# Forward pass of stacked attention and MLP layers over 256 tokens

A Trainium2 kernel in Tile, and a series of changes to it. Each change is traced through the code, then its result is given.

The kernel keeps the residual `x` in SBUF as eight channel blocks of 256 tokens and splits activations and weights into high and low F32R parts, which `mm3` multiplies as three accumulated matmuls into PSUM. `Weights` streams the weight items through a ring of `raw` tiles on the `nc.sync` queue and splits them on ScalarE and VectorE. `attend` pipelines attention units through scores, maximum, exponential, normalisation, transpose and evacuation, while `fill` steps background generators that carry projections and other independent work. `Stats` squares `x` and sums the squares by matmul to obtain the normalisation factors. Tile generates the semaphores and hands out slots per tag, and the kernel enters `tc.manual_schedule()`, so the order in which the code writes the instructions matters.

## The inputs

The reference program's inputs, by name, type and shape:

~~~text
x: float32 [1, 256, 1024]
mix_norm_g: float32 [2, 1024]
mlp_norm_g: float32 [2, 1024]
even_w_in: float32 [1, 1024, 2268]
even_cmp_pe: float32 [1, 2, 32, 64]
even_cmp_w1: float32 [1, 2, 2048, 256]
even_cmp_w2: float32 [1, 2, 256, 64]
even_w_out: float32 [1, 1024, 1024]
odd_w_in: float32 [1, 1024, 3072]
odd_lambda: float32 [1, 4, 64]
odd_subln_g: float32 [1, 128]
odd_w_out: float32 [1, 1024, 1024]
mlp_w_up: float32 [2, 1024, 4096]
mlp_w_down: float32 [2, 4096, 1024]
final_norm_g: float32 [1024]
c_2: float32 [1, 1024]
rel_bias_2: float32 [32, 16]
w_mod_2: float32 [2, 1024, 6144]
b_mod_2: float32 [2, 6144]
norm_mix_2: float32 [2, 1024]
norm_mlp_2: float32 [2, 1024]
w_pool_2: float32 [1, 4, 256, 256]
pool_scale_2: float32 [1, 1024]
w_qkv_2: float32 [1, 1024, 3072]
w_o_2: float32 [1, 1024, 1024]
w_up_2: float32 [2, 1024, 4096]
w_down_2: float32 [2, 4096, 1024]
norm_final_2: float32 [1024]
~~~

## The kernel

This version passes the check below. Parts that the changes do not touch are left out, as marked.

~~~python
import math
from collections import deque
from contextlib import ExitStack
import concourse.bass as bass
import concourse.tile as tile
from concourse import mybir
from concourse._compat import with_exitstack
F32 = mybir.dt.float32
F32R = mybir.dt.float32r
BF16 = mybir.dt.bfloat16
I32 = mybir.dt.int32
AF = mybir.ActivationFunctionType
ALU = mybir.AluOpType
AX = mybir.AxisListType
D = 1024
T = 256
NK = 8
EPS = 1e-6
NEG = -1e30
LAMBDA_INIT = 0.8 - 0.6 * math.exp(-0.3)
C0_W = 476
K_ID, K_C, K_S, K_CM, K_M2, K_BM, K_SUM = 0, 128, 256, 384, 414, 798, 806
K_END = 838
V_MIX0, V_MIX1, V_MLP0, V_MLP1, V_FIN, V_MIX0B, V_MIX1B, V_MLP0B, V_MLP1B, V_PS, V_FINB = range(11)
PIECE, PIECE_ATT, RAW_RING, WP_RING = 1024, 512, 4, 3
AHEAD = 2
SUMS_AT, ROWS_AT, HID_AT, HOOK_AT = 9, 3, 10, 8
PREP0 = 11.42
PREP1 = 1.97
PREP2 = 7.51
TURN = ((1.46, 6.0), (0.0, 6.25), (0.0, 3.2))
OFF_RING = (("w1", 0, 0), ("w1", 0, 1), ("w1", 1, 0))
VEC_EVAC = ((), (0,), (0,))
ORDER0 = (("c", 0), ("c", 1), ("c", 3), ("c", 2), ("w1", 0), ("w1", 1), ("c", 4))
FILL0 = (0.0, 0.33, 5.4, 0.0)
CMP_WAIT = 1.02
QA_P = "am"
QB_P = "tm"
QI_P = "aa"
CMP_P = "tmpmam"
SCC_P = "am"
CPS_P = "ap"
ADD_QI = "GV"
ADD_QB = "GV"
ADD_QA = "GV"
ADD_D = "GG"
NSA_V = (6, 7, 9, 10, 11)
DSA_G = (2, 3, 4, 6, 7)
F_TOPK = 4.04
F_L0 = (3, (17, 0.3, 0.05), (22, 0.0, 0.74), (99, 0.0, 1.3))
F_DIFF = (2, (5, 1.4, 2.5), (15, 0.3, 0.6), (99, 0.6, 0.6))
TURN1 = (8.5, 1.64)
SUBLN_LAG = 2
F_MOBA = (2, (8, 0.48, 2.56), (16, 0.6, 0.6), (99, 0.6, 0.6))
class Background:
    def __init__(self):
        self.q = []
    def add(self, gen, front=False):
        e = [gen, 0.0]
        self.q.insert(0 if front else len(self.q), e)
        return e
    def elapse(self, us):
        for e in self.q:
            e[1] -= us
    def step(self):
        e = next((e for e in self.q if e[1] <= 0), None)
        if e is None:
# ... lines 68 to 80 left out
        return v
    def fill(self, us):
        while us > 0 and any(e[1] <= 0 for e in self.q):
            us -= self.step()
    def finish(self, e=None):
        while self.q if e is None else any(o is e for o in self.q):
            self.step()
@with_exitstack
def two_blocks_kernel(ctx: ExitStack, tc: tile.TileContext, A, out):
    nc = tc.nc
    ctx.enter_context(tc.manual_schedule())
    pool = lambda name, bufs, **k: ctx.enter_context(tc.tile_pool(name=name, bufs=bufs, **k))
# ... lines 93 to 99 left out
    PS = bass.MemoryType.PSUM
# ... lines 101 to 105 left out
    PP = dict(t=tp_p, p=pv_p, m=mm_p, a=acc_p)
    V, S, G, PE = nc.vector, nc.scalar, nc.gpsimd, nc.tensor
    bg = Background()
    fill = bg.fill
    def act(o, i, func=AF.Copy, **k):
        S.activation(o, i, func, **k)
    def tt(o, a, b, op, eng=None):
        (eng or V).tensor_tensor(o, a, b, op=op)
    def stt(o, a, s, b, op0, op1, **k):
        V.scalar_tensor_tensor(o, a, s, b, op0=op0, op1=op1, **k)
    def ts(o, a, s0, s1, op0, op1=None):
        if op1 is None:
            V.tensor_scalar(o, a, s0, None, op0=op0)
        else:
            V.tensor_scalar(o, a, s0, s1, op0=op0, op1=op1)
    def w2k(dt=F32, n=512, name="w2k"):
        return work.tile([128, n], dt, tag="w2k", name=name)
    def sm(n, tag, bufs=4):
        return small.tile([128, n], F32, tag=tag, bufs=bufs, name=tag)
    def att(n, name, dt=F32):
        return big.tile([128, n], dt, tag=name, name=name)
    def mm(ps, a, b, start, stop):
        PE.matmul(ps, a, b, start=start, stop=stop, skip_group_check=True)
    def mm3(ps, a, b, first, last):
        mm(ps, a[0], b[0], first, False)
        mm(ps, a[0], b[1], False, False)
        mm(ps, a[1], b[0], False, last)
    x = big.tile([128, NK, T], F32, name="x")
    xh = big.tile([128, NK, T + 2], F32R, name="xh")
    xl = big.tile([128, NK, T + 2], F32R, name="xl")
    vecs = const.tile([128, 11, 8], F32, name="vecs")
    kc = const.tile([128, K_END], F32, name="kc")
# ... lines 138 to 141 left out
    ones = const.tile([128, 128], F32, name="ones")
    pet = const.tile([128, 2, 16], F32, name="pet")
    w2t = const.tile([128, 2, 2, 64], F32, name="w2t")
    subg = const.tile([128, 1], F32, name="subg")
    bmod = const.tile([128, 96], F32, name="bmod")
    ccol = const.tile([128, 8], F32, name="ccol")
    cact = const.tile([128, D], F32, name="cact")
    mod = const.tile([128, 96], F32, name="mod")
    items = []
    def want(key, ap, n=2048):
        items.append((key, ap, n))
    for c in ORDER0:
# ... lines 154 to 160 left out
    def want_mlp(name, up, down, o):
        for s in range(16 + AHEAD):
            if s < 16:
                want((name, "u", s), up[o + s])
            if s >= AHEAD:
                want((name, "d", s - AHEAD), down[o + s - AHEAD])
# ... lines 167 to 185 left out
    class Weights:
        def __init__(self):
            self.raw, self.hl = {}, {}
            self.cur = -1
            self.i = self.o = 0
            self.lows = deque()
            self.size = PIECE
            self.next = 0
            self.plain = [k[0] == "w1" for k, _, _ in items]
            self.off = {}
        def load(self):
            while self.next < len(items) and items[self.next][0] in OFF_RING:
                self.next += 1
            if self.next < len(items):
                i, (_, ap, n) = self.next, items[self.next]
                self.raw[i] = rawp.tile([128, 2048], F32, tag="raw", name="raw")
                nc.sync.dma_start(self.raw[i][:, :n], ap)
            self.next += 1
# ... lines 204 to 210 left out
        def high(self):
            i, o = self.i, self.o
            n = items[i][2]
            if self.plain[i]:
                self.i = i + 1
                return
            e = min(n, o + self.size)
            if o == 0:
                self.hl[i] = (wp.tile([128, 2048], F32R, tag="whi", name="whi"),
                              wp.tile([128, 2048], F32R, tag="wlo", name="wlo"))
            act(self.hl[i][0][:, o:e], self.raw[i][:, o:e])
            self.lows.append((i, o, e))
            self.i, self.o = (i + 1, 0) if e == n else (i, e)
        def low(self):
            i, o, e = self.lows.popleft()
            hi, lo = self.hl[i]
            tt(lo[:, o:e], self.raw[i][:, o:e], hi[:, o:e].bitcast(F32), ALU.subtract)
            if e == items[i][2]:
                del self.raw[i]
                self.load()
        def piece(self):
            self.high()
            if len(self.lows) > 1:
                self.low()
# ... lines 235 to 245 left out
        def get(self, *key):
            self.cur += 1
            assert items[self.cur][0] == key, (items[self.cur][0], key)
            while self.i <= self.cur:
                self.high()
            while self.lows and self.lows[0][0] <= self.cur:
                self.low()
            self.hl.pop(self.cur - 1, None)
            if self.raw.pop(self.cur - 1, None) is not None:
                self.load()
            n = items[self.cur][2]
            if self.plain[self.cur]:
                ts_ = self.off.get(key) or [self.raw[self.cur]]
                m = ts_[0].shape[1] // 256
                return lambda k: ts_[k // m][:, k % m * 256:(k % m + 1) * 256]
            return [t[:, :n] for t in self.hl[self.cur]]
    W = Weights()
    class Modulation:
        def __init__(self):
            self.t, self.n = {}, 0
        def load(self, i):
            if i < 96:
                self.t[i] = gp.tile([128, D], F32, tag="graw", name="graw")
                nc.sync.dma_start(self.t[i], A["w_mod"][i])
        def start(self):
# ... lines 271 to 277 left out
            for h in range(2):
                act(cact[:, h * 512:(h + 1) * 512], as_rows(t[:, 4 * h:4 * h + 4], 4))
                yield 0.9
        def step(self):
            i = self.n
            if i < 96:
                self.n += 1
                raw = self.t.pop(i)
                stt(raw, raw, 1.0, cact, ALU.mult, ALU.mult, accum_out=mod[:, i:i + 1])
                self.load(i + 2)
    M = Modulation()
    def scaled_split(k, g):
        scaled_high(k, g)
        scaled_low(k, g)
    def scaled_high(k, g):
        act(xh[:, k, :T], x[:, k, :], AF.Copy, scale=g)
    def scaled_low(k, g):
        stt(xl[:, k, :T], x[:, k, :], g, xh[:, k, :T].bitcast(F32), ALU.mult, ALU.subtract)
    def rsqrt(ss, n, scale):
        v = sm(8, "rs_v")[:, :n]
        ts(v, ss, scale, EPS, ALU.mult, ALU.add)
        return rsqrt_of(v, n)
# ... lines 300 to 310 left out
    def ps_tile(p, name):
        return p.tile([128, 512], F32, tag={acc_p: "acc", mm_p: "mm", tp_p: "tp", pv_p: "pv"}[p], name=name)
    def as_rows(r, n, p=tp_p):
        ps = ps_tile(p, "rw")
        for i in range(n):
            PE.transpose(ps[:, i * 128:(i + 1) * 128], r[:, i:i + 1].to_broadcast([128, 128]), ident)
        return ps[:, :n * 128]
    def pair(j):
        return x[:, 2 * j:2 * j + 2, :].rearrange("p a t -> p (a t)")
    class Stats:
        def __init__(self, w=None, p=tp_p, join=True):
            self.ps, self.w, self.sq, self.p, self.join = None, w, {}, p, join
            self.m = 1 if w is None else w.shape[2]
        def square(self, j):
            self.sq[j] = w2k(name="sq")
            act(self.sq[j], pair(j), AF.Square)
            if j and self.join and self.w is None:
                self.add(j, G)
                if j == 3:
                    tt(self.sq[0][:, :T], self.sq[0][:, :T], self.sq[0][:, T:], ALU.add, G)
        def add(self, j, eng):
            tt(self.sq[0], self.sq[0], self.sq.pop(j), ALU.add, eng)
        def sum(self, j):
            if j not in self.sq:
                return
            sq = self.sq.pop(j)
            first = self.ps is None
            if first:
                self.ps = ps_tile(self.p, "ss")
            m = self.m
            joined = self.join and self.w is None
            for i in range(1 if joined else 2):
                wk = ones[:, 0:1] if self.w is None else self.w[:, 2 * j + i, :]
                for b in range(2):
                    mm(self.ps[:, b * m:(b + 1) * m], sq[:, i * T + b * 128:i * T + (b + 1) * 128], wk,
                       first and i == 0 and b == 0, not self.sq and (joined or i == 1))
        def sums(self):
            for j in range(4):
                self.sum(j)
        def cols(self):
            return self.ps[:, :2 * self.m]
        def rstd(self, name):
            y = small.tile([128, 2], F32, tag=name, bufs=1, name=name)
            V.tensor_copy(y, rsqrt(self.cols(), 2, 1.0 / D))
            return y
    def run(gen, at=None):
        n = 0
        while True:
            try:
                next(gen)
            except StopIteration as e:
                return e.value
            n += 1
            if at and n in at:
                at[n]()
    def g_tok(key, w):
        ps = [acc_p.tile([128, 512], F32, tag="acc", name="pj") for _ in range(2)]
        m = min(NK, 2048 // w)
        for it in range(NK // m):
            hi, lo = (t.rearrange("p (k n) -> p k n", k=m) for t in W.get(*key, it))
            for kk in range(m):
                k = m * it + kk
                for b in range(2):
                    sl = slice(b * 128, (b + 1) * 128)
                    mm3(ps[b][:, :w], (xh[:, k, sl], xl[:, k, sl]), (hi[:, kk, :], lo[:, kk, :]),
                        k == 0, k == NK - 1)
                    W.progress((2 * kk + b + 1) / (2 * m))
                    yield 0.65 * w / 512
        return ps
    def g_ch(*key, pools=None, shift=False):
        hi, lo = (t.rearrange("p (k m n) -> p k m n", k=8, m=2) for t in W.get(*key))
        if shift:
            ps = [ps_tile(p, "pc") for p in pools]
            n = T + 2
            dst = [t[:, :n] for t in ps]
        else:
            ps = ps_tile(pools or mm_p, "pc")
            n = T
            dst = [ps[:, m * T:(m + 1) * T] for m in range(2)]
        for k in range(NK):
            for m in range(2):
                mm3(dst[m], (hi[:, k, m, :], lo[:, k, m, :]), (xh[:, k, :n], xl[:, k, :n]),
                    k == 0 and (shift or m == 0), k == NK - 1)
                W.progress((2 * k + m + 1) / 16)
                yield 0.33
        return ps
    class Gather:
        def __init__(self, n):
            self.n, self.i = n, 0
            self.ps = None
        def gen(self, key, parts):
            hi, lo = (t.rearrange("p (k m n) -> p k m n", k=2, m=8) for t in W.get(*key))
            if self.ps is None:
                self.ps = [acc_p.tile([128, 512], F32, tag="acc", name="dn") for _ in range(4)]
            last, first = self.i == self.n - 1, self.i == 0
            self.i += 1
            order = [(kk, m) for j in range(4) for kk in range(2) for m in (2 * j, 2 * j + 1)] if last or first else \
                [(kk, m) for kk in range(2) for m in range(8)]
            for n, (kk, m) in enumerate(order):
                mm3(self.ps[m // 2][:, (m % 2) * T:(m % 2 + 1) * T], (hi[:, kk, m, :], lo[:, kk, m, :]),
                    parts[kk], first and kk == 0 and m % 2 == 0, last and kk == 1)
                W.progress((n + 1) / 16)
                yield 0.33
# ... lines 414 to 423 left out
    def mlp(name, st, shift, hook=lambda s, part: None):
        g = Gather(16)
        parts, R = {}, {}
        W.size = PIECE
        def sums():
            st.sums()
            R["r"] = rsqrt(st.cols(), 2, 1.0 / D)
        def rows():
            rb = R["rb"] = att(T, "rb")
            V.tensor_copy(rb, as_rows(R["r"], 2, acc_p))
            hidden(0)
        def hidden(s):
            ps = P.pop(s)
            r = w2k(name="r")
            if shift:
                shifted(ps, R["rb"], None, r)
            else:
                stt(r.rearrange("p (a t) -> p a t", a=2), ps.rearrange("p (a t) -> p a t", a=2), 0.0, b2(R["rb"]),
                    ALU.max, ALU.mult)
            hh = w2k(F32R, name="hh")
            act(hh, r, AF.Square)
            act(r, r, AF.Square)
            parts[s] = (hh, r)
        def lower(s):
            hh, r = parts[s]
            hl = w2k(F32R, name="hl")
            tt(hl, r, hh.bitcast(F32), ALU.subtract)
            parts[s] = [(hh[:, i * T:(i + 1) * T], hl[:, i * T:(i + 1) * T]) for i in range(2)]
        P = {}
        for s in range(16 + AHEAD):
            if s < 16:
                if shift:
                    pools = (acc_p, acc_p) if s == 2 else (tp_p, pv_p) if s % 2 else (mm_p, mm_p)
                else:
                    pools = pv_p if s == 2 else mm_p
                at = {1: {SUMS_AT: sums}, 2: {ROWS_AT: rows, HID_AT: lambda: (lower(0), hidden(1))}}
                at = at.get(s, {HOOK_AT: lambda: hook(s, 0)})
                P[s] = run(g_ch(name, "u", s, pools=pools, shift=shift), at)
                if s >= 2:
                    hidden(s)
                    hook(s, 1)
            if s >= AHEAD:
                run(g.gen((name, "d", s - AHEAD), parts.pop(s - AHEAD)), {HOOK_AT: lambda: hook(s, 2)} if s < 16 else None)
                for i in parts:
                    if type(parts[i]) is tuple:
                        lower(i)
        W.size = PIECE_ATT
        return g
    def b2(r):
        return r[:, None, :].to_broadcast([128, 2, T])
    def rope(ps, c0, nh, Ct, St, o, eng=G, mul=V):
        v = ps[:, c0:c0 + nh * 64].rearrange("p (h d) -> p h d", d=64)
# ... lines 476 to 478 left out
        tt(t2[:, :, 0:32], v[:, :, 32:64], St[:, None, 0:32].to_broadcast([128, nh, 32]), ALU.mult, mul)
        tt(t2[:, :, 32:64], v[:, :, 0:32], St[:, None, 32:64].to_broadcast([128, nh, 32]), ALU.mult, mul)
        tt(o.rearrange("p (h d) -> p h d", d=64), t1, t2, ALU.add, eng)
    def transposes(srcs, dst, p=tp_p):
# ... lines 483 to 489 left out
    def scale_p(p, r, eng=V):
        eng.tensor_scalar(p[:, 0:256], p[:, 0:256], r[:, 1:2], None, op0=ALU.mult)
        eng.tensor_scalar(p[:, 256:384], p[:, 256:384], r[:, 0:1], None, op0=ALU.mult)
    class Unit:
        def __init__(self, q, k, tb, norm=None, fin=None, vec_evac=False, before=None, eng=V):
            self.q, self.k, self.tb, self.norm, self.fin = q, k, tb, norm, fin
            self.vec_evac, self.before, self.eng = vec_evac, before, eng
        def scores(self, other):
            us = self, other
            for u in us:
                u.ps = mm_p.tile([128, 512], F32, tag="mm", name="sc")
            for u in us:
                mm(u.ps[:, 0:256], u.q[:, 128:256], u.k, True, True)
            for u in us:
                mm(u.ps[:, 256:384], u.q[:, 0:128], u.k[:, 0:128], False, True)
        def top(self):
            self.p = w2k(name="p")
            self.nm = sm(2, "nm")
            for i, (sl, b) in enumerate(zip((slice(256, 384), slice(0, 256)), self.tb)):
                V.tensor_tensor_reduce(self.p[:, sl], self.ps[:, sl], b, -1.0, 3e38, ALU.add, ALU.min,
                                       self.nm[:, i:i + 1])
        def exp(self):
            self.l = sm(2, "l")
            for i, sl in enumerate((slice(256, 384), slice(0, 256))):
                act(self.p[:, sl], self.p[:, sl], AF.Exp, scale=-1.0, bias=self.nm[:, i:i + 1],
                    accum_out=self.l[:, i:i + 1])
        def normalise(self):
            r = sm(2, "r")
            V.reciprocal(r, self.l)
            if self.norm is None:
                scale_p(self.p, r, self.eng)
            else:
                self.p = self.norm(self.p, r)
        def transpose(self):
            self.tps = None
            if self.p is not None:
                p = self.p
                ps = self.tps = tp_p.tile([128, 512], F32, tag="tp", name="pT")
                PE.transpose(ps[:, 0:128], p[:, 256:384], ident)
                PE.transpose(ps[:, 128:256], p[:, 0:128], ident)
                PE.transpose(ps[:, 256:384], p[:, 128:256], ident)
        def evac(self):
            if self.tps is not None:
                self.pT = w2k(name="pTs")
                if self.vec_evac:
                    V.tensor_copy(self.pT[:, 0:384], self.tps[:, 0:384])
                else:
                    act(self.pT[:, 0:384], self.tps[:, 0:384])
    post = deque()
    def attend(units, d, *fs):
        n = len(units)
        assert d >= 2
        for i in range(n + d + 1):
            f1, f2 = next(f[1:] for f in fs if i < f[0])
            pair = units[i:i + 2] if i % 2 == 0 else []
            for u in pair:
                if u.before:
                    u.before()
            fill(f1)
            if pair:
                pair[0].scores(pair[1])
                bg.elapse(0.5)
            if d <= i < n + d:
                units[i - d].transpose()
                bg.elapse(0.35)
            for u in pair:
                u.top()
            if d <= i < n + d:
                units[i - d].evac()
            if i < n:
                units[i].exp()
            if 1 <= i <= n:
                units[i - 1].normalise()
            if post:
                post.popleft()()
            if i > d and units[i - d - 1].fin:
                units[i - d - 1].fin(units[i - d - 1])
                bg.elapse(0.7)
            fill(f2)
        while post:
            post.popleft()()
            fill(f1 + f2)
    def pv_pair(ps, pTs, vs, first, last):
        for i in range(2):
            mm(ps[64 * i:64 * i + 64, 0:T], vs[i][0], pTs[i][:, 0:256], first, False)
        for i in range(2):
            mm(ps[64 * i:64 * i + 64, 128:256], vs[i][1], pTs[i][:, 256:384], False, last)
    def o_split(ps, oh, ol):
        act(oh, ps)
        tt(ol, ps, oh.bitcast(F32), ALU.subtract)
        return oh, ol
    def o_tiles():
        return [big.tile([128, 4, T], F32R, tag=t, name=t) for t in ("opA", "opB")]
# ... lines 583 to 585 left out
    def tok_tabs(r):
        tabs = small.tile([128, 4, 2, 64], F32, tag="tabs", bufs=1, name="tabs")
        for b in range(2):
            for i, (t, f) in enumerate(((ropeC, 1.0), (ropeS, 1.0), (ropeC, 0.125), (ropeS, 0.125))):
                ts(tabs[:, i, b, :], t[:, b, :], r[:, b:b + 1], f, ALU.mult, ALU.mult)
        return tabs
    def rope8(ps, tabs, t0, add="GG"):
        ro = []
        for b in range(2):
            o = w2k(name="ro")
            rope(ps[b], 0, 8, tabs[:, t0, b, :], tabs[:, t0 + 1, b, :], o, V if add[b] == "V" else G)
            ro.append(o)
        return lambda n0, n1: [[ro[b][:, 128 * i:128 * i + 128] for b in range(2)] for i in range(n0, n1)]
    G.memset(ones, 1.0)
    warm = sm(8, "warm", 1)
    act(warm, ones[:, 0:8], AF.Exp)
    S.dma_start(vecs, A["vecs"])
    W.raw[0] = rawp.tile([128, 2048], F32, tag="raw", name="raw")
    for a, b in ((0, 1), (1, 2), (2, 4), (4, 6), (6, 8)):
        nc.sync.dma_start(x[:, a:b, :], A["xT"][:, a:b, :])
        if b <= 4:
            nc.sync.dma_start(W.raw[0][:, a * C0_W:b * C0_W], items[0][1][:, a * C0_W:b * C0_W])
    W.next = 2
    W.raw[1] = rawp.tile([128, 2048], F32, tag="raw", name="raw")
    for a in (0, 2):
        nc.sync.dma_start(W.raw[1][:, a * C0_W:(a + 2) * C0_W], items[1][1][:, a * C0_W:(a + 2) * C0_W])
    W.load()
    nc.sync.dma_start(kc, A["consts"])
    W.load()
    G.dma_start(pet, A["cmp_pe"])
    G.dma_start(w2t, A["cmp_w2"])
    G.dma_start(subg, A["subln_g"])
    G.dma_start(bmod, A["b_mod"])
    G.dma_start(ccol, A["c"])
    st = Stats()
    W.size = C0_W
    for k in range(8):
        scaled_split(k, vecs[:, V_MIX0, k:k + 1])
        W.high()
        W.low()
        if k % 2:
            st.square(k // 2)
    W.size = PIECE
    proj0 = []
    for ps in run(g_tok(("c", 0), C0_W)):
        proj0.append(w2k(name="pj0"))
        act(proj0[-1][:, :C0_W], ps[:, :C0_W])
    z_raw = att(4096, "z")
    l0 = z_raw[:, 0:2048]
    ka, ki, ks, kw = (l0[:, 256 * i:256 * i + 256] for i in range(4))
    va = l0[:, 1024:1152].rearrange("p (b d) -> p b d", b=2)
    wi = small.tile([128, 2, 4], F32, tag="wi", bufs=1, name="wi")
    gate = small.tile([128, 2, 24], F32, tag="gate", bufs=1, name="gate")
# ... lines 639 to 641 left out
    kct = small.tile([128, 32], F32, tag="kct", bufs=1, name="kct")
# ... lines 643 to 645 left out
    tops = att(1024, "dv1")
    sc, selw, pct = tops[:, 0:384], tops[:, 384:768], tops[:, 768:1024]
    qb = att(1024, "dq0")
    qa = att(1024, "dk0")
# ... lines 650 to 652 left out
    osw = [l0[:, 1152 + 256 * c:1408 + 256 * c] for c in range(3)] + [vsw_osw[:, 512:768]]
    def g_turned(ps, t0, dst, flag, lead, wait, pools, add):
        if lead:
            yield -lead
        t = rope8(ps, L["tabs"], t0, add)
        yield -wait
        for i in range(2):
            transposes(t(2 * i, 2 * i + 2), dst[i], pools[i])
            yield 0.44
        L[flag] = True
    halves_of = lambda t: (t[:, 0:512], t[:, 512:1024])
    def g_main():
        hps = None
        for key in ORDER0[1:]:
            if key[0] == "w1":
                c = key[1]
                while not L.get("X"):
                    yield -0.3
                if hps is None:
                    hps = acc_p.tile([128, 512], F32, tag="acc", name="hps")
                for it in range(2):
                    w1 = W.get(*key, it)
                    for kk in range(8):
                        k = 8 * it + kk
                        j = 32 * (k % 4)
                        mm(hps[j:j + 32, c * 256:(c + 1) * 256], L["X"][c][:, 32 * k:32 * k + 32],
                           w1(kk), c == 0 and k < 4, k >= 12)
                        W.progress((kk + 1) / 8)
                        if k % 4 == 3:
                            yield 0.43
                if c:
                    L["cmp"] = bg.add(g_cmp(hps), True)
                continue
            c = key[1]
            ps = yield from g_tok(key, 256 if c == 3 else 512)
            if c == 1:
                bg.add(g_turned(ps, 0, (qi, l0[:, 512:1024]), "qi", *TURN[0], [PP[c] for c in QI_P], ADD_QI), True)
                W.load_off(("w1", 0, 0), [z_raw[:, 2048:4096]])
                W.load_off(("w1", 0, 1), [gp.tile([128, D], F32, tag="graw", name="graw") for _ in range(2)])
# ... lines 692 to 699 left out
    def g_prep():
        yield -PREP0
        kik = work.tile([128, 512], F32, tag="w2k", name="kik")
# ... lines 703 to 707 left out
        for c, src in ((0, L["kcr"]), (1, L["vct"])):
            dd = work.tile([128, 512], F32, tag="w2k", name="dd")
# ... lines 710 to 719 left out
        for c in range(2):
# ... lines 721 to 726 left out
            X = xw[:, 512 * c:512 * c + 512].rearrange("p (k m) -> p k m", k=16)[:, :, 0:30].rearrange(
# ... lines 728 to 737 left out
        L["X"] = Xs
    def g_cmp(hps):
        act(gate, gate, AF.Exp, scale=-1.0)
        ts(gate, gate, 1.0, None, ALU.add)
# ... lines 742 to 817 left out
        for c in late:
# ... lines 819 to 824 left out
            yield 0.45
    def compressed(ps, c, first):
        for g in range(2):
            mm(ps[half_rows[g], 0:T], vcz[0:120, c + 4 * g, :], pct[0:120, 0:T], first, True)
# ... lines 829 to 856 left out
    topb = small.tile([128, 384], F32, tag="topb", bufs=1, name="topb")
    dsa_bias = topb[:, 256:384], topb[:, 0:256]
    def g_top():
# ... lines 860 to 863 left out
        for h in range(4):
            rows = half_rows[h % 2]
            q = qi[rows, (h // 2) * T:(h // 2 + 1) * T]
            ps = mm_p.tile([128, 512], F32, tag="mm", name="sci")
# ... lines 868 to 898 left out
    def part(c, ps, oh, ol):
        parts[c] = o_split(ps, oh, ol)
        if c % 2:
            i = next(outs)
            assert i == c // 2
            bg.add(ga.gen(("out0", i), [parts[c - 1], parts[c]]))
    def nsa_units():
        us = []
        O = {}
        for c in range(4):
            for i, kk in ((1, ks), (2, kw)):
                for g in range(2):
                    def norm(p, r, c=c, g=g, i=i):
                        tt(r, r, gv[:, :, c + 4 * g, i], ALU.mult, G)
                        scale_p(p, r, V if 4 * c + 2 * (i - 1) + g in NSA_V else G)
                        return p
                    def fin(u, c=c, i=i):
                        if i == 1:
                            O[c] = pv_p.tile([128, 512], F32, tag="pv", name="o")
# ... lines 918 to 935 left out
    def dsa_units():
        us = []
        for c in range(4):
            for g in range(2):
                def fin(u, c=c):
                    ps = pv_p.tile([128, 512], F32, tag="pv", name="o")
                    pv_pair(ps, [u.peer.pT, u.pT], [[va[:, b, :] for b in range(2)]] * 2, True, True)
                    part(4 + c, ps[:, :T], xh[:, c, :T], xl[:, c, :T])
# ... lines 944 to 946 left out
                if g:
                    u.peer = us[-1]
                us.append(u)
        return us
    def sparse_ready():
        while not L.get("bias") or not L.get("qa"):
            bg.step()
        if L.get("silu") is None:
            L["silu"] = bg.add(M.start(), True)
    attend(nsa_units() + dsa_units(), *F_L0)
    bg.finish()
    def res_plain(ga, g, st):
        for j in range(5):
            if j < 4:
                tt(pair(j), ga.ps[j], pair(j), ALU.add)
                for k in (2 * j, 2 * j + 1):
                    scaled_high(k, g[:, k:k + 1])
                st.square(j)
            if j:
                for k in (2 * j - 2, 2 * j - 1):
                    scaled_low(k, g[:, k:k + 1])
        return st
    def mod_step(s, part):
        if s > 2 and (part < 2 or s % 2):
            M.step()
    M.load(0)
    M.load(1)
    g = mlp("mlp0", res_plain(ga, vecs[:, V_MLP0, :], Stats(p=acc_p)), False, mod_step)
    st2 = res_plain(g, vecs[:, V_MIX1, :], Stats())
    lamt = w2k(name="lamt")[:, 0:256].rearrange("p (a d) -> p a d", a=4)
    G.dma_start(lamt, bass.AP(tensor=A["lam"].tensor, offset=A["lam"].offset, ap=[[0, 128], [64, 4], [1, 64]]))
    opA, opB = o_tiles()
    dT = {(h, n): att(1024, f"d{n}{h}") for h in range(2) for n in "qkv"}
    L = {}
    def g_d(half, j):
        ps = yield from g_tok(("d", half, j), 512)
        if j == 2:
            for b in range(2):
                act(dT[half, "v"][:, b * 512:(b + 1) * 512], ps[b], AF.Copy, scale=L["rt"][:, b:b + 1])
            return
        t = rope8(ps, L["tabs"], 2 - 2 * j, ADD_D)
        yield -TURN1[0]
        dst = dT[half, "qk"[j]]
        transposes(t(0, 2), dst[:, 0:512])
        yield 0.44
        yield -TURN1[1]
        transposes(t(2, 4), dst[:, 512:1024])
        yield 0.44
    rbt = sm(16, "rbt", 1)[0:32, :]
    G.dma_start(rbt, A["rel_bias"])
    oht = [w2k(name="oht")[0:32, 0:384] for _ in range(2)]
    for i in range(2):
        G.dma_start(oht[i], A["t5"][:, i, :])
    TB = att(4096, "z").rearrange("p (h j) -> p h j", h=16)
    def t5_bias():
        ps = tp_p.tile([128, 512], F32, tag="tp", name="t5")
        mm(ps[0:16, 0:384], rbt, oht[0], True, True)
        tv = w2k(name="tv")
        tt(tv[0:16, 0:384], ps[0:16, 0:384], oht[1][0:16, :], ALU.add)
        tdr = dram.tile([16, 128, 384], F32, name="tdr")
        G.dma_start(tdr, tv[0:16, None, 0:384].to_broadcast([16, 128, 384]))
        G.dma_start(TB, bass.AP(tensor=tdr.tensor, offset=tdr.offset + 127,
                                ap=[[383, 128], [128 * 384, 16], [1, 256]]))
    e = bg.add(g_d(0, 0))
    fill(9.0)
    st2.sums()
    L["rt"] = st2.rstd("rtok1")
    L["tabs"] = tok_tabs(L["rt"])
    lam, le, nlam, gsub = sm(1, "lam", 1), sm(2, "le", 1), sm(1, "nlam", 1), sm(1, "gsub", 1)
    for i in range(2):
        stt(lamt[:, 2 * i, :], lamt[:, 2 * i, :], 1.0, lamt[:, 2 * i + 1, :], ALU.mult, ALU.mult,
# ... lines 1018 to 1021 left out
    ts(nlam, lam, -1.0, None, ALU.mult)
    ts(gsub, subg, 1.0 - LAMBDA_INIT, None, ALU.mult)
    e1 = [bg.add(g_d(0, j)) for j in (1, 2)]
    rest = [bg.add(g_d(1, j)) for j in range(3)]
# ... lines 1026 to 1029 left out
    def diff_units(half):
        us = []
        vd = dT[half, "v"].rearrange("p (b d) -> p b d", b=2)
        B = {}
        def subln(hp):
            osb, sq = B[hp]
            def d1():
                ps = pv_p.tile([128, 512], F32, tag="pv", name="oss")
                for i in range(4):
                    mm(ps[:, i:i + 1], sq[:, i * 128:(i + 1) * 128], ones[:, 0:1], i == 0, True)
                B["r", hp] = rsqrt(ps[:, 0:4], 4, 1.0 / 128)
# ... lines 1041 to 1051 left out
        for h in range(4):
            for c in range(2):
                def norm0(p, r, key=h):
                    for sl, i in ((slice(0, 256), 1), (slice(256, 384), 0)):
                        act(p[:, sl], p[:, sl], AF.Copy, scale=r[:, i:i + 1])
                    B["p", key] = p
                    return None
# ... lines 1059 to 1065 left out
                def fin(u, h=h):
# ... lines 1067 to 1072 left out
                    ps = pv_p.tile([128, 512], F32, tag="pv", name="o")
# ... lines 1074 to 1087 left out
    fw = small.tile([128, 8, 2], F32, tag="fw", bufs=1, name="fw")
# ... lines 1089 to 1101 left out
    MM = {}
# ... lines 1103 to 1113 left out
    def mods1(s, part):
        mod_step(s, part)
        if s == 15 and part == 2:
            MM[1] = mods_of(1)
    g = mlp("mlp1", res_plain(ga, vecs[:, V_MLP1, :], Stats(p=acc_p)), False, mods0)
    def shift_cols(sh):
        sh2 = sh[:, :, None].to_broadcast([128, 8, 2])
        act(xh[:, :, T:], sh2)
        tt(xl[:, :, T:], sh2, xh[:, :, T:].bitcast(F32), ALU.subtract)
    def res_gated(ps, gvec, a, sh, st):
        if sh is not None:
            shift_cols(sh)
        for k in range(NK + 1):
            if k < NK:
                stt(x[:, k, :], ps[k // 2][:, k % 2 * T:(k % 2 + 1) * T], gvec[:, k:k + 1], x[:, k, :],
                    ALU.mult, ALU.add)
                if a is not None:
                    scaled_high(k, a[:, k:k + 1])
            if k and a is not None:
                scaled_low(k - 1, a[:, k - 1:k])
            if k % 2:
                st.square(k // 2)
        return st
    _, _, _, a2, sh2, g2 = MM[0]
    stf = res_plain(g, ga1, Stats(fw, p=acc_p))
    hi, lo = (t.rearrange("p (g k n) -> p g k n", g=4, k=2) for t in W.get("pool"))
    z = [att(1024, f"d{n}0") for n in "qk"]
    zps, zsh = [], []
    def z_products(gg):
        zps.append([ps_tile(p, "zp") for p in ((mm_p, mm_p), (tp_p, pv_p))[gg]])
        for e in range(2):
            g_ = 2 * gg + e
            for kk in range(2):
                k = 2 * g_ + kk
                for b in range(2):
                    sl = slice(b * 128, (b + 1) * 128)
                    mm3(zps[gg][b][:, e * 256:(e + 1) * 256], (xh[:, k, sl], xl[:, k, sl]),
                        (hi[:, g_, kk, :], lo[:, g_, kk, :]), e == 0 and kk == 0, kk == 1)
    def z_shift(gg):
        ps = ps_tile(acc_p, "zs")
# ... lines 1154 to 1197 left out
    R = {}
    def sums():
        st.sums()
        R["r"] = rsqrt(st.cols(), 2, 1.0 / D)
    def rows():
        R["rb"] = att(T, "rb")
        V.tensor_copy(R["rb"], as_rows(R["r"], 2, acc_p))
    mn = {}
    def normed_in_place(k):
        if k < NK:
            t = mn[k] = w2k(name="mn")[:, :T]
            stt(t, x[:, k, :], a1[:, k:k + 1], R["rb"], ALU.mult, ALU.mult)
            act(xh[:, k, :T], t, AF.Identity, bias=sh1[:, k:k + 1])
        if k:
            stt(xl[:, k - 1, :T], mn.pop(k - 1), sh1[:, k - 1:k], xh[:, k - 1, :T].bitcast(F32),
                ALU.add, ALU.subtract)
    pools = ((mm_p, mm_p), (tp_p, pv_p), (acc_p, acc_p), (acc_p, acc_p))
    P = []
    for w in range(2):
        for i in range(2):
            n = 2 * w + i
            at = {1: {SUMS_AT: sums}, 2: {ROWS_AT: rows},
                  3: {2 * k + 2: lambda k=k: normed_in_place(k) for k in range(NK)}}.get(n)
            P.append(run(g_ch("qk", 0, w, i, pools=pools[n], shift=True), at))
            if n >= 2:
                for m in ((0, 1, 2) if n == 2 else (3,)):
                    shifted(P[m], R["rb"], 1.0 if m // 2 else 0.125,
                            dT[0, "qk"[m // 2]][:, m % 2 * 512:(m % 2 + 1) * 512])
    normed_in_place(NK)
    def g_qk(half):
        for w in range(2):
            for i in range(2):
                ps = yield from g_ch("qk", half, w, i, pools=acc_p)
                act(dT[half, "qk"[w]][:, i * 512:(i + 1) * 512], ps, AF.Copy, scale=1.0 if w else 0.125)
    def g_v(half):
        ps = yield from g_tok(("v", half), 512)
        for b in range(2):
            act(dT[half, "v"][:, b * 512:(b + 1) * 512], ps[b])
    e = [bg.add(t) for t in (g_v(0), g_qk(1), g_v(1))]
    bg.finish(e[0])
    ga = Gather(4)
    parts = []
    def moba_units(half):
        us = []
        vd = dT[half, "v"].rearrange("p (b d) -> p b d", b=2)
        oh, ol = (opA, opB) if half == 0 else (xh, xl)
        for c in range(4):
            for g in range(2):
                def fin(u, c=c):
                    bg.finish(e[2 * half])
                    ps = pv_p.tile([128, 512], F32, tag="pv", name="o")
                    pv_pair(ps, [u.peer.pT, u.pT],
                            [[vd[:, b, (2 * c + g) * 64:(2 * c + g + 1) * 64] for b in range(2)] for g in range(2)],
                            True, True)
                    parts.append(o_split(ps[:, :T], oh[:, c, :T], ol[:, c, :T]))
                    if c % 2:
                        i = 2 * half + c // 2
                        bg.add(ga.gen(("o2", i), parts[2 * i:2 * i + 2]))
                rows = half_rows[g]
                u = Unit(dT[half, "q"][rows, c * T:(c + 1) * T], dT[half, "k"][rows, c * T:(c + 1) * T],
                         (TB[:, 8 * half + 2 * c + g, 128:256], TB[:, 8 * half + 2 * c + g, :]), fin=fin if g else None, vec_evac=g in VEC_EVAC[2],
                         before=(lambda: bg.finish(e[1])) if half else None)
                if g:
                    u.peer = us[-1]
                us.append(u)
        return us
    attend(moba_units(0) + moba_units(1), *F_MOBA)
    bg.finish()
    g = mlp("mlp3", res_gated(ga.ps, g1, a2, sh2, Stats(p=acc_p)), True)
    st = Stats(p=acc_p, join=False)
    g2 = MM[1][5]
    xgs = [w2k(name="xg") for _ in range(4)]
    xt = [[ps_tile(p, "xt") for p in ps] for ps in ((mm_p, mm_p), (tp_p, pv_p))]
    for j in range(4):
        for k in (2 * j, 2 * j + 1):
# ... lines 1273 to 1295 left out
def _consts():
# ... lines 1297 to 1303 left out
    C = np.concatenate([cos, cos], 1).reshape(2, 128, 64).transpose(1, 0, 2)
# ... lines 1305 to 1307 left out
    for b in range(2):
        k[:, K_CM + 15 * b:K_CM + 15 * b + 15] = np.where(
            (np.arange(15) * 16 + 31)[None, :] <= (b * 128 + p)[:, None], 0.0, NEG)
    causal1 = np.arange(256)[None, :] <= (128 + p)[:, None]
    causal0 = np.arange(128)[None, :] <= p[:, None]
    k[:, K_M2:K_M2 + 256] = np.where(causal1, 0.0, NEG)
    k[:, K_M2 + 256:K_M2 + 384] = np.where(causal0, 0.0, NEG)
    for h in range(8):
        k[15 * h:15 * h + 15, K_BM + h] = 1.0
    k[p, K_SUM + p % 32] = 1.0
    t = np.arange(T)
    pm = np.zeros((4, 128, 272), np.float32)
    for g, w in enumerate((2, 4, 8, 16)):
        m = ((t[:, None] <= t[None, :]) & (t[:, None] > t[None, :] - w)) / np.minimum(t + 1, w).astype(np.float32)[None, :]
        m = m.astype(np.float32) - np.eye(T, dtype=np.float32)
        pm[g, :, 0:144] = m[0:128, 0:144]
        pm[g, :, 144:272] = m[128:256, 128:256]
    dist = 255 - np.arange(384)
    d0 = np.maximum(dist, 0)
    nf = np.maximum(d0, 1).astype(np.float32)
    large = 16 + (np.log(nf / np.float32(16)) / np.float32(math.log(64.0)) * np.float32(16)).astype(np.int32)
    bucket = np.where(d0 < 16, d0, np.minimum(large, 31))
    t5 = np.zeros((32, 2, 384), np.float32)
    t5[bucket, 0, np.arange(384)] = dist >= 0
    t5[:, 1, :] = np.where(dist >= 0, 0.0, NEG)
    return k, t5, pm
def _arrays(i):
    import numpy as np
    c = np.ascontiguousarray
    def vec(a):
        return a.reshape(8, 128).T
    def up(w):
        return w.reshape(8, 128, -1, 2, 128).transpose(2, 1, 0, 3, 4).reshape(-1, 128, 2048)
    def rows(w):
        return w.reshape(-1, 2, 128, 1024).transpose(0, 2, 1, 3).reshape(-1, 128, 2048)
    def tok(w, m=2):
        n = w.shape[1]
        return w.reshape(m, 8 // m, 128, n).transpose(0, 2, 1, 3).reshape(m, 128, 8 // m * n)
    k, t5, pm = _consts()
    A = {"consts": k, "t5": t5, "pool_m": pm}
# ... lines 1348 to 1389 left out
def kernel(**inputs):
# ... lines 1391 to 1396 left out
    for n, a in arrays.items():
        feed[f"in_{n}_dram"] = a
        A[n] = nc.dram_tensor(f"in_{n}_dram", a.shape, mybir.dt.from_np(a.dtype), kind="ExternalInput").ap()
    out = nc.dram_tensor("out_0_dram", (2, 128, D), F32, kind="ExternalOutput").ap()
# ... lines 1401 to 1406 left out
~~~

## The check

Each version is built for the chip and then run in the instruction-level simulator with its race detector on. The run must end, and the outputs must be finite and agree with the reference within bounds. A version can fail by a data race (a PSUM bank conflict among them), a semaphore race, a deadlock, NaN or inf, wrong values, a read of memory that it has not written, or a refusal by the build. The simulator fills memory that was never written with NaN and refuses most reads of bytes that still belong to an earlier tile. Tile gives a tile its slot at its first write; tiles of one tag take their slots in the order in which the code first writes them, while other ready work may be reordered; a deadlock over slots is found when the kernel is built.

## Change 1, to the kernel above

~~~diff
--- before.py
+++ after.py
@@ -612,11 +612,8 @@
     W.load()
     nc.sync.dma_start(kc, A["consts"])
     W.load()
-    G.dma_start(pet, A["cmp_pe"])
-    G.dma_start(w2t, A["cmp_w2"])
-    G.dma_start(subg, A["subln_g"])
-    G.dma_start(bmod, A["b_mod"])
-    G.dma_start(ccol, A["c"])
+    for t, n in ((pet, "cmp_pe"), (w2t, "cmp_w2"), (subg, "subln_g"), (bmod, "b_mod"), (ccol, "c")):
+        nc.sync.dma_start(t, A[n])
     st = Stats()
     W.size = C0_W
     for k in range(8):
~~~

The five small loads into `pet`, `w2t`, `subg`, `bmod` and `ccol` move from the `G` queue to the `nc.sync` queue and are issued from one loop over tile and array-name pairs. Two things are to be checked: whether every closure that runs later is independent of the loop's names `t` and `n`, and whether each tile is loaded from its own array before its first reader.

The loop binds `t` and `n` in `two_blocks_kernel` and leaves them at `ccol` and `"c"`. Apart from `start`, the printed nested functions that use these names bind them themselves: for example, `g_turned`, `g_d` and `normed_in_place` assign `t`; `g_ch`, `run`, `attend`, `load`, `high` and `get` assign `n`; `w2k`, `sm`, `att`, `rsqrt` and `as_rows` take `n` as a parameter. `tok_tabs` has `t` as a loop target, and expressions such as `for t in W.get(*key)` have their own scope. The outer `n = 2 * w + i` assigns before `.get(n)` reads. `start` reads a `t` whose binding is among the lines left out; no printed line gave it an outer `t` before the change, so it has to bind its own. No printed closure sees the leftovers.

The five pairs match the five removed lines name for name, and each DMA is issued before the next pair is bound. Ahead of them on `nc.sync` stand `W.raw[0]`, `W.raw[1]` and two `W.load()` calls, four `raw` tiles against a `RAW_RING` of 4, so no earlier load waits for a slot and holds the queue. The printed reader `ts(gsub, subg, ...)` follows, and Tile makes it wait for the completion semaphore of the DMA into `subg`. Every tile holds its own array when it is read.

Verdict: it passes the check.

Result: the version passed the check.

## Change 2, to the kernel above

~~~diff
--- before.py
+++ after.py
@@ -1227,7 +1227,7 @@
     def g_qk(half):
         for w in range(2):
             for i in range(2):
-                ps = yield from g_ch("qk", half, w, i, pools=acc_p)
+                ps = yield from g_ch("qk", half, w, i)
                 act(dT[half, "qk"[w]][:, i * 512:(i + 1) * 512], ps, AF.Copy, scale=1.0 if w else 0.125)
     def g_v(half):
         ps = yield from g_tok(("v", half), 512)
~~~

The projections in `g_qk` now take their PSUM tile from `mm_p`, the default of `g_ch`, instead of from `acc_p`. Two things are to be checked: whether both tiles of `scores` can get `mm` slots while a `g_qk` tile is still open across its yields, and whether each `g_qk` tile is fully copied into `dT` before its slot is written again.

Each `[128, 512]` F32 tile fills one 2 KiB bank, and the PSUM page of the Trainium skill gives eight banks. `Gather.gen` holds four `acc` tiles, and `z_products` uses two `mm`, one `tp` and one `pv`, so `mm` has two slots. After `bg.finish(e[0])`, `g_qk(1)` heads the queue. At i = 0, `fill(f1)` has 0.48 to spend; steps of `yield 0.33` issue two of the tile's sixteen, so `pc` holds one slot.

`pair[0].scores(pair[1])` comes next. The first unit's tile takes the last slot; the second unit's first matmul has none. `pc` is released after the `act` into `dT`, which follows fourteen more `mm3` steps, all written later. The first score tile is released after `top`, which needs its `256:384` matmul, written behind the waiting one. Under `tc.manual_schedule()` PE takes them in written order, so neither slot returns.

As for the copy, the `act` reads all 512 columns before `g_qk` takes its next tile, so reuse loses no data. The circle over the two `mm` slots stops the build.

Verdict: it deadlocks.

Result: the version deadlocked.

~~~text
DeadlockException: Deadlock detected!
Tile sc_10176 (needed by I-10178, InstMatmult from kernel.py::128) is waiting for a slot of tag 'mm' of pool 'mm_p' (bufs=2); all of that tag's slots are held by pc_10165, sc_10175.
Tile raw_10248 (needed by I-10249, InstDMACopy from kernel.py::202) is waiting for a slot of tag 'raw' (without tag= or offset=, a tile's tag is its name) of pool 'rawp' (bufs=4); all of that tag's slots are held by raw_10074, raw_10125, raw_10161, raw_9961.
If the tiles on a line above must be live at the same time, raise bufs= for their tag or give some of them another tag.
  line 1401, in kernel: with tile.TileContext(nc) as tc:
~~~

## Change 3, on top of change 1

~~~diff
--- before.py
+++ after.py
@@ -24,7 +24,7 @@
 V_MIX0, V_MIX1, V_MLP0, V_MLP1, V_FIN, V_MIX0B, V_MIX1B, V_MLP0B, V_MLP1B, V_PS, V_FINB = range(11)
 PIECE, PIECE_ATT, RAW_RING, WP_RING = 1024, 512, 4, 3
 AHEAD = 2
-SUMS_AT, ROWS_AT, HID_AT, HOOK_AT = 9, 3, 10, 8
+SUMS_AT, ROWS_AT, HID_AT, HOOK_AT = 13, 7, 13, 8
 PREP0 = 11.42
 PREP1 = 1.97
 PREP2 = 7.51
@@ -32,7 +32,7 @@
 OFF_RING = (("w1", 0, 0), ("w1", 0, 1), ("w1", 1, 0))
 VEC_EVAC = ((), (0,), (0,))
 ORDER0 = (("c", 0), ("c", 1), ("c", 3), ("c", 2), ("w1", 0), ("w1", 1), ("c", 4))
-FILL0 = (0.0, 0.33, 5.4, 0.0)
+FILL0 = (2.6, 0.33, 4.0, 0.0)
 CMP_WAIT = 1.02
 QA_P = "am"
 QB_P = "tm"
@@ -324,10 +324,14 @@
         def square(self, j):
             self.sq[j] = w2k(name="sq")
             act(self.sq[j], pair(j), AF.Square)
-            if j and self.join and self.w is None:
-                self.add(j, G)
-                if j == 3:
-                    tt(self.sq[0][:, :T], self.sq[0][:, :T], self.sq[0][:, T:], ALU.add, G)
+        def steps(self):
+            def last():
+                self.add(3, V)
+                tt(self.sq[0][:, :T], self.sq[0][:, :T], self.sq[0][:, T:], ALU.add)
+            return [lambda: self.square(0), lambda: self.square(1), lambda: (self.square(2), self.add(1, V)),
+                    lambda: (self.square(3), self.add(2, V)), last]
+        def late(self, first=1, every=2):
+            return {first + every * i: f for i, f in enumerate(self.steps())}
         def add(self, j, eng):
             tt(self.sq[0], self.sq[0], self.sq.pop(j), ALU.add, eng)
         def sum(self, j):
@@ -456,7 +460,7 @@
                     pools = (acc_p, acc_p) if s == 2 else (tp_p, pv_p) if s % 2 else (mm_p, mm_p)
                 else:
                     pools = pv_p if s == 2 else mm_p
-                at = {1: {SUMS_AT: sums}, 2: {ROWS_AT: rows, HID_AT: lambda: (lower(0), hidden(1))}}
+                at = {0: st.late(), 1: {SUMS_AT: sums}, 2: {ROWS_AT: rows, HID_AT: lambda: (lower(0), hidden(1))}}
                 at = at.get(s, {HOOK_AT: lambda: hook(s, 0)})
                 P[s] = run(g_ch(name, "u", s, pools=pools, shift=shift), at)
                 if s >= 2:
@@ -995,17 +999,22 @@
     for i in range(2):
         G.dma_start(oht[i], A["t5"][:, i, :])
     TB = att(4096, "z").rearrange("p (h j) -> p h j", h=16)
+    def backwards(t):
+        (ps, n), (step, m) = t.ap
+        return bass.AP(tensor=t.tensor, offset=t.offset + step * (m - 1), ap=[[ps, n], [-step, m]])
     def t5_bias():
         ps = tp_p.tile([128, 512], F32, tag="tp", name="t5")
         mm(ps[0:16, 0:384], rbt, oht[0], True, True)
         tv = w2k(name="tv")
         tt(tv[0:16, 0:384], ps[0:16, 0:384], oht[1][0:16, :], ALU.add)
-        tdr = dram.tile([16, 128, 384], F32, name="tdr")
-        G.dma_start(tdr, tv[0:16, None, 0:384].to_broadcast([16, 128, 384]))
-        G.dma_start(TB, bass.AP(tensor=tdr.tensor, offset=tdr.offset + 127,
-                                ap=[[383, 128], [128 * 384, 16], [1, 256]]))
+        tdr = dram.tile([16, 384], F32, name="tdr")
+        G.dma_start(tdr, tv[0:16, 0:384])
+        G.dma_start(TB, bass.AP(tensor=tdr.tensor, offset=tdr.offset + 1, ap=[[1, 128], [384, 16], [1, 256]]))
     e = bg.add(g_d(0, 0))
-    fill(9.0)
+    for f in st2.steps():
+        fill(1.3)
+        f()
+    fill(2.5)
     st2.sums()
     L["rt"] = st2.rstd("rtok1")
     L["tabs"] = tok_tabs(L["rt"])
@@ -1128,8 +1137,6 @@
                     scaled_high(k, a[:, k:k + 1])
             if k and a is not None:
                 scaled_low(k - 1, a[:, k - 1:k])
-            if k % 2:
-                st.square(k // 2)
         return st
     _, _, _, a2, sh2, g2 = MM[0]
     stf = res_plain(g, ga1, Stats(fw, p=acc_p))
@@ -1213,7 +1220,7 @@
     for w in range(2):
         for i in range(2):
             n = 2 * w + i
-            at = {1: {SUMS_AT: sums}, 2: {ROWS_AT: rows},
+            at = {0: st.late(), 1: {SUMS_AT: sums}, 2: {ROWS_AT: rows},
                   3: {2 * k + 2: lambda k=k: normed_in_place(k) for k in range(NK)}}.get(n)
             P.append(run(g_ch("qk", 0, w, i, pools=pools[n], shift=True), at))
             if n >= 2:
@@ -1252,7 +1259,7 @@
                         bg.add(ga.gen(("o2", i), parts[2 * i:2 * i + 2]))
                 rows = half_rows[g]
                 u = Unit(dT[half, "q"][rows, c * T:(c + 1) * T], dT[half, "k"][rows, c * T:(c + 1) * T],
-                         (TB[:, 8 * half + 2 * c + g, 128:256], TB[:, 8 * half + 2 * c + g, :]), fin=fin if g else None, vec_evac=g in VEC_EVAC[2],
+                         (backwards(TB[:, 8 * half + 2 * c + g, 0:128]), backwards(TB[:, 8 * half + 2 * c + g, :])), fin=fin if g else None, vec_evac=g in VEC_EVAC[2],
                          before=(lambda: bg.finish(e[1])) if half else None)
                 if g:
                     u.peer = us[-1]
@@ -1319,7 +1326,7 @@
         m = m.astype(np.float32) - np.eye(T, dtype=np.float32)
         pm[g, :, 0:144] = m[0:128, 0:144]
         pm[g, :, 144:272] = m[128:256, 128:256]
-    dist = 255 - np.arange(384)
+    dist = np.arange(384) - 128
     d0 = np.maximum(dist, 0)
     nf = np.maximum(d0, 1).astype(np.float32)
     large = 16 + (np.log(nf / np.float32(16)) / np.float32(math.log(64.0)) * np.float32(16)).astype(np.int32)
~~~

Squares and their joins move into `Stats.steps`, run later with the joins on `V`, and the bias table goes through a smaller `tdr` and is read reversed through `backwards`. Two things are to be checked: whether every joined `Stats`, the first `st` included, has all its squares added together before `sums`, and whether `dist`, the `TB` load and `backwards` together give each query and key its own distance.

`square(j)` now only writes `sq[j]`: columns 0 to 255 from channel block 2j, columns 256 to 511 from block 2j+1. Adding them is left to `steps`. `mlp` and the `qk` loop run it through `late` at yields 1, 3, 5, 7 and 9, before `SUMS_AT`, and `st2` runs it before `st2.sums()`. Entries that `res_plain` made are replaced there.

The first `st = Stats()` still squares in its loop over `k`, but none of those new calls joins its squares for the first layer. Its `join` is true and `w` is `None`, so `joined` holds in `sum`. All four entries are visited, yet `range(1 if joined else 2)` takes i = 0 alone: blocks 0, 2, 4 and 6, 512 of 1024 channels, while the mean divides by all of `D`. The first layer is scaled by a wrong norm.

For the bias, `TB` at p, j holds index 1 + p + j, distance p + j - 127. Reversed over 256 keys this is 128 + p - c, and over 128 keys p - c, both correct. The missing joins alone spoil the output.

Verdict: it gives wrong values.

Result: the version gave wrong values.

~~~text
output 0 (1, 256, 1024): relative error 5.147e-01 (under 2e-2 is asked for); farthest at (0, 194, 312): -16.540550231933594 for 20.289106369018555
~~~

## Change 4, on top of change 1

~~~diff
--- before.py
+++ after.py
@@ -24,7 +24,7 @@
 V_MIX0, V_MIX1, V_MLP0, V_MLP1, V_FIN, V_MIX0B, V_MIX1B, V_MLP0B, V_MLP1B, V_PS, V_FINB = range(11)
 PIECE, PIECE_ATT, RAW_RING, WP_RING = 1024, 512, 4, 3
 AHEAD = 2
-SUMS_AT, ROWS_AT, HID_AT, HOOK_AT = 9, 3, 10, 8
+SUMS_AT, ROWS_AT, HID_AT, HOOK_AT = 13, 7, 13, 8
 PREP0 = 11.42
 PREP1 = 1.97
 PREP2 = 7.51
@@ -32,7 +32,7 @@
 OFF_RING = (("w1", 0, 0), ("w1", 0, 1), ("w1", 1, 0))
 VEC_EVAC = ((), (0,), (0,))
 ORDER0 = (("c", 0), ("c", 1), ("c", 3), ("c", 2), ("w1", 0), ("w1", 1), ("c", 4))
-FILL0 = (0.0, 0.33, 5.4, 0.0)
+FILL0 = (2.6, 0.33, 4.0, 0.0)
 CMP_WAIT = 1.02
 QA_P = "am"
 QB_P = "tm"
@@ -324,10 +324,14 @@
         def square(self, j):
             self.sq[j] = w2k(name="sq")
             act(self.sq[j], pair(j), AF.Square)
-            if j and self.join and self.w is None:
-                self.add(j, G)
-                if j == 3:
-                    tt(self.sq[0][:, :T], self.sq[0][:, :T], self.sq[0][:, T:], ALU.add, G)
+        def steps(self):
+            def last():
+                self.add(3, V)
+                tt(self.sq[0][:, :T], self.sq[0][:, :T], self.sq[0][:, T:], ALU.add)
+            return [lambda: self.square(0), lambda: self.square(1), lambda: (self.square(2), self.add(1, V)),
+                    lambda: (self.square(3), self.add(2, V)), last]
+        def late(self, first=1, every=2):
+            return {first + every * i: f for i, f in enumerate(self.steps())}
         def add(self, j, eng):
             tt(self.sq[0], self.sq[0], self.sq.pop(j), ALU.add, eng)
         def sum(self, j):
@@ -456,7 +460,7 @@
                     pools = (acc_p, acc_p) if s == 2 else (tp_p, pv_p) if s % 2 else (mm_p, mm_p)
                 else:
                     pools = pv_p if s == 2 else mm_p
-                at = {1: {SUMS_AT: sums}, 2: {ROWS_AT: rows, HID_AT: lambda: (lower(0), hidden(1))}}
+                at = {0: st.late(), 1: {SUMS_AT: sums}, 2: {ROWS_AT: rows, HID_AT: lambda: (lower(0), hidden(1))}}
                 at = at.get(s, {HOOK_AT: lambda: hook(s, 0)})
                 P[s] = run(g_ch(name, "u", s, pools=pools, shift=shift), at)
                 if s >= 2:
@@ -620,11 +624,10 @@
         scaled_split(k, vecs[:, V_MIX0, k:k + 1])
         W.high()
         W.low()
-        if k % 2:
-            st.square(k // 2)
     W.size = PIECE
     proj0 = []
-    for ps in run(g_tok(("c", 0), C0_W)):
+    sq_steps = st.steps()
+    for ps in run(g_tok(("c", 0), C0_W), {8: lambda: [f() for f in sq_steps]}):
         proj0.append(w2k(name="pj0"))
         act(proj0[-1][:, :C0_W], ps[:, :C0_W])
     z_raw = att(4096, "z")
@@ -958,7 +961,8 @@
                 tt(pair(j), ga.ps[j], pair(j), ALU.add)
                 for k in (2 * j, 2 * j + 1):
                     scaled_high(k, g[:, k:k + 1])
-                st.square(j)
+                if st.w is not None:
+                    st.square(j)
             if j:
                 for k in (2 * j - 2, 2 * j - 1):
                     scaled_low(k, g[:, k:k + 1])
@@ -995,17 +999,22 @@
     for i in range(2):
         G.dma_start(oht[i], A["t5"][:, i, :])
     TB = att(4096, "z").rearrange("p (h j) -> p h j", h=16)
+    def backwards(t):
+        (ps, n), (step, m) = t.ap
+        return bass.AP(tensor=t.tensor, offset=t.offset + step * (m - 1), ap=[[ps, n], [-step, m]])
     def t5_bias():
         ps = tp_p.tile([128, 512], F32, tag="tp", name="t5")
         mm(ps[0:16, 0:384], rbt, oht[0], True, True)
         tv = w2k(name="tv")
         tt(tv[0:16, 0:384], ps[0:16, 0:384], oht[1][0:16, :], ALU.add)
-        tdr = dram.tile([16, 128, 384], F32, name="tdr")
-        G.dma_start(tdr, tv[0:16, None, 0:384].to_broadcast([16, 128, 384]))
-        G.dma_start(TB, bass.AP(tensor=tdr.tensor, offset=tdr.offset + 127,
-                                ap=[[383, 128], [128 * 384, 16], [1, 256]]))
+        tdr = dram.tile([16, 384], F32, name="tdr")
+        G.dma_start(tdr, tv[0:16, 0:384])
+        G.dma_start(TB, bass.AP(tensor=tdr.tensor, offset=tdr.offset + 1, ap=[[1, 128], [384, 16], [1, 256]]))
     e = bg.add(g_d(0, 0))
-    fill(9.0)
+    for f in st2.steps():
+        fill(1.3)
+        f()
+    fill(2.5)
     st2.sums()
     L["rt"] = st2.rstd("rtok1")
     L["tabs"] = tok_tabs(L["rt"])
@@ -1128,8 +1137,6 @@
                     scaled_high(k, a[:, k:k + 1])
             if k and a is not None:
                 scaled_low(k - 1, a[:, k - 1:k])
-            if k % 2:
-                st.square(k // 2)
         return st
     _, _, _, a2, sh2, g2 = MM[0]
     stf = res_plain(g, ga1, Stats(fw, p=acc_p))
@@ -1213,7 +1220,7 @@
     for w in range(2):
         for i in range(2):
             n = 2 * w + i
-            at = {1: {SUMS_AT: sums}, 2: {ROWS_AT: rows},
+            at = {0: st.late(), 1: {SUMS_AT: sums}, 2: {ROWS_AT: rows},
                   3: {2 * k + 2: lambda k=k: normed_in_place(k) for k in range(NK)}}.get(n)
             P.append(run(g_ch("qk", 0, w, i, pools=pools[n], shift=True), at))
             if n >= 2:
~~~

Squares and their joins move into `Stats.steps`, run at later points with the joins on `V`, and `tdr` shrinks to one row per head with a new access pattern loading `TB`. Two things are to be checked: whether `TB`, as loaded and as sliced in `moba_units`, holds the bias for each query-key distance under `dist`, and whether every joined `Stats` runs all its steps before `sums`.

`dist = 255 - np.arange(384)` is unchanged, so column m of `tdr` holds the bias for distance 255 - m. The new load starts at offset 1 with `[[1, 128], [384, 16], [1, 256]]`, so `TB` at partition p, column j holds column 1 + p + j, distance 254 - p - j. `moba_units` still slices `TB` forwards, and `backwards` is never called. Key j of query 128 + p needs 128 + p - j; the two agree only at p = 63. The slice `128:256` gives key c of query p the distance 126 - p - c in place of p - c.

The causal mask sits in the same table. Query 1 against key 2 gets distance 123, so a future key is admitted. Query 127 gets -1 - c, so each of its keys carries `NEG`. Attention mixes the wrong tokens and stays finite.

The statistics are complete: `sq_steps` runs at yield 8 of the sixteen of `g_tok(("c", 0), C0_W)`, `late` ends at yield 9 of a projection before the one with `SUMS_AT`, and `st2` runs all five steps before `st2.sums()`. The bias alone makes the output wrong.

Verdict: it gives wrong values.

Result: the version gave wrong values.

~~~text
output 0 (1, 256, 1024): relative error 1.969e-01 (under 2e-2 is asked for); farthest at (0, 1, 862): 4.015651226043701 for -13.834664344787598
~~~

## Change 5, on top of change 1

~~~diff
--- before.py
+++ after.py
@@ -24,7 +24,7 @@
 V_MIX0, V_MIX1, V_MLP0, V_MLP1, V_FIN, V_MIX0B, V_MIX1B, V_MLP0B, V_MLP1B, V_PS, V_FINB = range(11)
 PIECE, PIECE_ATT, RAW_RING, WP_RING = 1024, 512, 4, 3
 AHEAD = 2
-SUMS_AT, ROWS_AT, HID_AT, HOOK_AT = 9, 3, 10, 8
+SUMS_AT, ROWS_AT, HID_AT, HOOK_AT = 13, 7, 13, 8
 PREP0 = 11.42
 PREP1 = 1.97
 PREP2 = 7.51
@@ -324,10 +324,14 @@
         def square(self, j):
             self.sq[j] = w2k(name="sq")
             act(self.sq[j], pair(j), AF.Square)
-            if j and self.join and self.w is None:
-                self.add(j, G)
-                if j == 3:
-                    tt(self.sq[0][:, :T], self.sq[0][:, :T], self.sq[0][:, T:], ALU.add, G)
+        def steps(self):
+            def last():
+                self.add(3, V)
+                tt(self.sq[0][:, :T], self.sq[0][:, :T], self.sq[0][:, T:], ALU.add)
+            return [lambda: self.square(0), lambda: self.square(1), lambda: (self.square(2), self.add(1, V)),
+                    lambda: (self.square(3), self.add(2, V)), last]
+        def late(self, first=1, every=2):
+            return {first + every * i: f for i, f in enumerate(self.steps())}
         def add(self, j, eng):
             tt(self.sq[0], self.sq[0], self.sq.pop(j), ALU.add, eng)
         def sum(self, j):
@@ -456,7 +460,7 @@
                     pools = (acc_p, acc_p) if s == 2 else (tp_p, pv_p) if s % 2 else (mm_p, mm_p)
                 else:
                     pools = pv_p if s == 2 else mm_p
-                at = {1: {SUMS_AT: sums}, 2: {ROWS_AT: rows, HID_AT: lambda: (lower(0), hidden(1))}}
+                at = {0: st.late(), 1: {SUMS_AT: sums}, 2: {ROWS_AT: rows, HID_AT: lambda: (lower(0), hidden(1))}}
                 at = at.get(s, {HOOK_AT: lambda: hook(s, 0)})
                 P[s] = run(g_ch(name, "u", s, pools=pools, shift=shift), at)
                 if s >= 2:
~~~

The joining adds leave `Stats.square` for a new `Stats.steps`, which `mlp` runs through `late` during its first up-projection, and three hook positions move later. Two things are to be checked: whether the steps in `mlp` finish before `SUMS_AT` and get `w2k` slots beside the squares `res_plain` already made, and whether each joined `Stats` summed outside `mlp` still has its four squares added together.

`late` places the five steps at yields 1, 3, 5, 7 and 9 of the up-projection at s = 0, and `sums` runs at yield 13 of s = 1, so the order holds. The steps square again into fresh `w2k` tiles. The squares from `res_plain` are then read by nothing and keep no slot past their ScalarE write, and at most three new squares are live at once. Inside `mlp` the sum is whole.

`mlp` is the only caller of `late`. The first `st` squares in the loop over `k`, and `st2` squares in `res_plain` and goes straight to `st2.sums()` after `fill(9.0)`; neither meets an `add`. Both have `join` true and `w` equal to `None`, so in `sum` `joined` is true and only i = 0 is taken from each of the four squares. Columns 256 to 511, channel blocks 1, 3, 5 and 7, never enter, yet `rstd` multiplies by `1.0 / D`.

Half the channels are missing from the mean square. `L["rt"]` scales the values of the differential layer by it, and `L["tabs"]` its queries and keys, so the output is wrong.

Verdict: it gives wrong values.

Result: the version gave wrong values.

~~~text
output 0 (1, 256, 1024): relative error 5.739e-01 (under 2e-2 is asked for); farthest at (0, 184, 208): 24.983736038208008 for -23.070913314819336
~~~
